# A change to a kernel

A Trainium2 kernel in Tile. Each change is traced through the code before it is run; then its result is given, and at the end why.

## The inputs

From the reference program:

~~~python
D_MODEL = 1024
BATCH = 1
SEQ = 128
DEPTH = 1
DEC_BATCH = 1
DEC_SEQ = 512
PAST_LEN = 128
GRID_W = 64
D_A = 512
NH_A = 4
DH_A = D_A // NH_A
CHUNK = 128
D_B = 512
CONV_W = 31
D_FF = 2816
FFN_CONV = 3
N_MOD = 6
SPLIT_SIZES = (D_A, D_A, D_A, D_A, NH_A, NH_A, NH_A, NH_A, 2 * D_B, D_MODEL, D_MODEL)
IN_COLS = 4 * D_A + 4 * NH_A + 2 * D_B + 2 * D_MODEL
FORGET_BIAS = 3.0
EPS = 1e-6
kernel_name = "hybrid_mlstm_conformer_dit_step"
_first_inputs = setup_inputs
_narrow_inputs = setup_inputs
~~~

The reference program's inputs, by name, type and shape:

~~~text
x_prompt: float32 [1, 128, 1024]
x_sample: float32 [1, 512, 1024]
c: float32 [1, 1024]
state_C: float32 [1, 1, 2, 4, 128, 128]
state_n: float32 [1, 1, 2, 4, 128]
state_m: float32 [1, 1, 2, 4]
c_ctx: float32 [1024]
w_ada: float32 [1, 1024, 6144]
b_ada: float32 [1, 6144]
norm1_g: float32 [1, 1024]
w_in: float32 [1, 1024, 5136]
b_in: float32 [1, 5136]
mlstm_norm_g: float32 [1, 512]
w_proj_a: float32 [1, 512, 1024]
conv_dw_w: float32 [1, 31, 512]
conv_dw_b: float32 [1, 512]
conv_ln_g: float32 [1, 512]
conv_ln_b: float32 [1, 512]
w_proj_b: float32 [1, 512, 1024]
w_out: float32 [1, 1024, 1024]
norm2_g: float32 [1, 1024]
w_up: float32 [1, 1024, 5632]
ffn_dw_w: float32 [1, 3, 3, 2816]
ffn_dw_b: float32 [1, 2816]
w_down: float32 [1, 2816, 1024]
final_norm_g: float32 [1024]
~~~

## The kernel

This version passes the check below. Parts that the changes do not touch are left out, as marked.

~~~python
from contextlib import ExitStack
import numpy as np
import concourse.bass as bass
import concourse.tile as tile
from concourse import mybir
from concourse._compat import with_exitstack
F32 = mybir.dt.float32
F32R = mybir.dt.float32r
BF16 = mybir.dt.bfloat16
AF = mybir.ActivationFunctionType
ALU = mybir.AluOpType
P = 128
D = 1024
KD = D // P
NCTX = 128
NLAT = 512
T = NCTX + NLAT
TH = T // 2
NH = 4
NCH = T // P
CONV_W = 31
PADW = 15
TF = 656
D_FF = 2816
NF = D_FF // P
NFH = NF // 2
GRID_W = 64
ROWP = GRID_W + 1
NROW = NLAT // GRID_W
GF = NCTX + 1 + NROW * ROWP
EPS = 1e-6
QS = float(P) ** -0.5
BIG = 1e30
_COLS = {}
# ... lines 35 to 41 left out
NCOLS = _n
NSEL = 128 + 128 + 4 + 8 + 8
NMASK = 2 * 128
UPS = [list(range(0, NFH + 1)), list(range(NFH + 1, NF))]
DNS = [list(range(0, NFH)), list(range(NFH, NF))]
NPRE = 2
NA = 48
NA2 = 10
def _blocks():
    b = []
    for k in range(KD):
        b += [("u", k, 0), ("u", k, 4)]
    for m in range(1, 4):
        for c in (m, m + 4):
            b += [("u", k, c) for k in range(KD)]
    for m in range(4):
        b += [("k", k, m) for k in range(KD)]
    for hf in range(2):
        for k in range(KD):
            b += [("v", k, 2 * hf), ("v", k, 2 * hf + 1)]
    b += [("g", k, 0) for k in range(KD)]
    b += [("q", k, m) for m in range(4) for k in range(KD)]
    b += [(nm, k, m) for m in range(NPRE) for nm in ("ga", "gb") for k in range(KD)]
    b += [("o", k, m) for m in range(4) for k in range(KD)]
    for m in range(8):
        if m + NPRE < 8:
            b += [(nm, k, m + NPRE) for nm in ("ga", "gb") for k in range(KD)]
        b += [("pa", k, m) for k in range(4)]
        b += [("pb", k, m) for k in range(4)]
    for m in range(8):
        b += [("wo", k, m) for k in range(KD)]
    for fs, ks in zip(UPS, DNS):
        for f in fs:
            b += [("up", k, f) for k in range(KD)]
            b += [("up", k, NF + f) for k in range(KD)]
        b += [("dn", f, m) for m in range(2) for f in ks[:-1]]
        b += [("dn", ks[-1], m) for m in range(2)]
        b += [("dn", f, m) for m in range(2, 8) for f in ks]
    return b
BLOCKS = _blocks()
GB = 8
NGRP = -(-len(BLOCKS) // GB)
class _Timed:
    def __init__(self, eng, clock, key):
        self._eng, self._clock, self._key = eng, clock, key
    def __getattr__(self, name):
        fn = getattr(self._eng, name)
        def call(*args, **kw):
            out = kw.get("out", args[0] if args else None)
            n = 1
            for d in out.shape[1:]:
                n *= d
            fast = name in ("tensor_scalar", "tensor_copy", "memset")
            self._clock.add(self._key, 70 + n / (1.92 if fast else 0.96))
            return fn(*args, **kw)
        return call
class _Order:
    def __init__(self):
        self.now = 0.0
        self.free = {}
        self.side = []
        self.bg = []
    def add(self, key, ns):
        self.free[key] = max(self.free.get(key, 0.0), self.now) + ns
    def spawn(self, gen):
        t = [self.now, gen, False]
        self.side.append(t)
        self._go(t)
        return t
    def _go(self, t):
        try:
            t[0] = self.now + 1000.0 * (next(t[1]) or 0.0)
        except StopIteration:
            t[2] = True
            self.side.remove(t)
    def step(self, ns):
        self.now += ns
        for t in list(self.side):
            if not t[2] and t[0] <= self.now:
                self._go(t)
        while self.bg and self.free.get("V", 0.0) < self.now + 600.0:
            self.bg.pop(0)()
    def finish(self, *tasks):
        for t in tasks:
            while not t[2]:
                self.now = max(self.now, t[0])
                self.step(0.0)
                if not t[2] and t[0] <= self.now:
                    self._go(t)
    def flush_bg(self):
        while self.bg:
            self.bg.pop(0)()
@with_exitstack
def tile_trunk(
    ctx: ExitStack,
    tc: tile.TileContext,
    xT: bass.AP,
    cols_d: bass.AP,
    crow_d: bass.AP,
    sel_d: bass.AP,
    mask_d: bass.AP,
# ... lines 143 to 150 left out
):
    nc = tc.nc
    od = _Order()
    V = _Timed(nc.vector, od, "V")
    S, G, PE = nc.scalar, nc.gpsimd, nc.tensor
    Q = nc.sync
    cp = ctx.enter_context(tc.tile_pool(name="cp", bufs=1))
    ap = ctx.enter_context(tc.tile_pool(name="ap", bufs=NA))
    sp = ctx.enter_context(tc.tile_pool(name="sp", bufs=3))
    wp = ctx.enter_context(tc.tile_pool(name="wp", bufs=3))
    sm = ctx.enter_context(tc.tile_pool(name="sm", bufs=2))
    mmp = ctx.enter_context(tc.tile_pool(name="mmp", bufs=2, space=bass.MemoryType.PSUM))
    psp = ctx.enter_context(tc.tile_pool(name="psp", bufs=4, space=bass.MemoryType.PSUM))
    ctx.enter_context(tc.manual_schedule())
    first = ExitStack()
    adp = first.enter_context(tc.tile_pool(name="adp", bufs=6))
    def A(shape, dt=F32, name="a"):
        return ap.tile(shape, dt, tag="A", name=name)
    def small(shape, name):
        if shape[1] >= 64:
            return A(shape, name=name)
        return sm.tile(shape, F32, tag=name, name=name)
    def mm_ps():
        return mmp.tile([P, 2, 512], F32, tag="mm", name="mm")
    def ps():
        return psp.tile([P, 512], F32, tag="ps", name="ps")
    def halves(t):
        return t[:, 0:T].rearrange("p (h n) -> p h n", h=2)
    HALF = [slice(0, TH), slice(TH, T)]
    cols = cp.tile([P, NCOLS], F32, name="cols")
    Q.dma_start(cols, cols_d)
    sel = cp.tile([P, NSEL], F32, name="sel")
    Q.dma_start(sel, sel_d)
    ident = sel[:, 0:128]
    adasel = sel[:, 128:256]
    sel8 = sel[:, 260:268]
    def col(name, i=0):
        a = _COLS[name][0] + i
        return cols[:, a:a + 1]
    def colr(name):
        a, b = _COLS[name]
        return cols[:, a:b]
# ... lines 193 to 195 left out
    def load(g):
        if g in stage or g in ready or g >= NGRP:
            return
        t = sp.tile([P, GB * P], F32, tag="st", name="wst")
        Q.dma_start(t, w_d[g])
        stage[g] = t
    def prep(g):
        if g in ready or g >= NGRP:
            return
        load(g)
        src = stage.pop(g)
        hi = wp.tile([P, GB * P], F32R, tag="wh", name="wh")
        lo = wp.tile([P, GB * P], F32R, tag="wl", name="wl")
        S.activation(hi, src, AF.Copy)
        V.tensor_sub(lo, src, hi.bitcast(F32))
        ready[g] = (hi, lo)
    state = {"g": -1}
    def W(b, width=P, ahead=True):
        g, o = divmod(bidx[b], GB)
        if ahead and g > state["g"]:
            state["g"] = g
            for gg in range(g, g + 3):
                prep(gg)
            for gg in range(g + 3, g + 5):
                load(gg)
        hi, lo = ready[g]
        return hi[:, o * P:o * P + width], lo[:, o * P:o * P + width]
    def three(out, whl, xhl, first, last):
        (wh, wl), (xh, xl) = whl, xhl
        for o, s in out:
            PE.matmul(o, lhsT=wh, rhs=xh[:, s], start=first, stop=False)
        for o, s in out:
            PE.matmul(o, lhsT=wh, rhs=xl[:, s], start=False, stop=False)
        for o, s in out:
            PE.matmul(o, lhsT=wl, rhs=xh[:, s], start=False, stop=last)
        od.step(3 * sum((s.stop - s.start) for _, s in out) / 2.4)
    def mtile(mat, m, ks, xs, pt=None, first=True, last=True):
        pt = mm_ps() if pt is None else pt
        outs = [(pt[:, h, 0:TH], HALF[h]) for h in range(2)]
        for i, k in enumerate(ks):
            three(outs, W((mat, k, m)), xs[i], first and i == 0, last and i == len(ks) - 1)
        return pt
    def split(src, name, hi=None, lo=None):
        hi = A([P, T], F32R, name + "h") if hi is None else hi
        lo = A([P, T], F32R, name + "l") if lo is None else lo
        S.activation(hi, src, AF.Copy)
        V.tensor_sub(lo, src, hi.bitcast(F32))
        return hi, lo
    ones32 = cp.tile([P, 32], F32, name="ones32")
    V.memset(ones32, 1.0)
    bgrp = T // 4
    def colsum_into(pc, tile_, n, first, last):
        for g in range(4):
            PE.matmul(pc[32 * g:32 * g + 32, 0:n], lhsT=ones32, rhs=tile_[:, g * n:(g + 1) * n],
                      start=first, stop=last, tile_position=(0, 32 * g))
        od.now += n / 0.6
    def bcast(r, n):
        out = []
        for h in range(2):
            pt = ps()
            for j in range(2):
                g = 2 * h + j
                PE.matmul(pt[:, j * n:(j + 1) * n], lhsT=sel[:, 256 + g:257 + g].to_broadcast([P, P]), rhs=r,
                          start=True, stop=True)
            out.append(pt[:, 0:2 * n])
        od.now += 4 * n / 0.6
        return out
    def rstd(src, w, scale, name):
        v = small([P, w], name + "v")
        V.tensor_scalar(v, src, scale, EPS, op0=ALU.mult, op1=ALU.add)
        y = small([P, w], name + "y")
        S.activation(y, v, AF.Ln)
        S.activation(y, y, AF.Exp, scale=-0.5)
        t = small([P, w], name + "t")
        V.tensor_mul(t, y, y)
        V.scalar_tensor_tensor(t, t, -0.5, v, op0=ALU.mult, op1=ALU.mult)
        V.scalar_tensor_tensor(y, t, 1.5, y, op0=ALU.add, op1=ALU.mult)
        return y
# ... lines 274 to 279 left out
    def ada1_load(j):
        t = [adp.tile([P, 4, 256], F32, tag="ad1", name="adst") for _ in range(2)]
        for i in range(2):
            Q.dma_start(t[i], ada1_d[j, :, 4 * i:4 * i + 4, :])
        adst[j] = t
# ... lines 285 to 287 left out
    sc_pad = cp.tile([P, KD, 32], F32, name="sc_pad")
    V.memset(sc_pad, 0.0)
    V.tensor_scalar(sc_pad[:, :, 0:2], th.rearrange("p (k c) -> p k c", c=2), 0.5, None, op0=ALU.mult)
    mods = cp.tile([P, 48, 2], F32, name="mods")
    sc1p = cp.tile([P, 8], F32, name="sc1p")
    V.tensor_scalar(sc1p, colr("b_ada")[:, 8:16], 1.0, None, op0=ALU.add)
    halfc = cp.tile([P, 40], F32, name="halfc")
    HC = {}
    o = 0
    for nm in ("b_ua", "b_ub", "b_o", "mlstm_g", "ln_g", "ln_b", "b_ga", "b_gb"):
        a, b = _COLS[nm]
        V.tensor_scalar(halfc[:, o:o + b - a], cols[:, a:b], 0.5, None, op0=ALU.mult)
        HC[nm] = o
        o += b - a
    bqs = cp.tile([P, 4], F32, name="bqs")
    V.tensor_scalar(bqs, colr("b_q"), QS, None, op0=ALU.mult)
    pc = ps()
    for j in range(KD):
        sq = A([P, T], name="sq")
        S.activation(sq, x[j], AF.Square)
        colsum_into(pc, sq, bgrp, j == 0, j == KD - 1)
    r1 = rstd(pc[:, 0:bgrp], bgrp, 1.0 / D, "rs")
    rb = bcast(r1, bgrp)
    def hcol(name, i):
        return halfc[:, HC[name] + i:HC[name] + i + 1]
    def modulate(src, sh, a1, j, name):
        for c, s in ((0, slice(0, NCTX)), (1, slice(NCTX, T))):
            V.tensor_scalar(src[:, s], src[:, s], a1[:, j, c:c + 1], sh[:, j, c:c + 1],
                            op0=ALU.mult, op1=ALU.add)
        return split(src, name)
    a1 = cp.tile([P, 8, 2], F32, name="a1")
    hs = []
    pu = [mm_ps(), mm_ps()]
    def ada1(j):
        st = adst.pop(j)
        pr = ps()
        for k in range(KD):
            g = k % 4
            PE.matmul(pr[32 * g:32 * g + 32, 0:256], lhsT=sc_pad[:, k, :], rhs=st[k // 4][:, k % 4, :],
                      start=(k < 4), stop=(k >= 4), tile_position=(0, 32 * g))
        mrow = small([P, 256], "mrow")
        S.activation(mrow, pr[:, 0:256], AF.Copy)
        return mrow
    def ada1_cols(j, mrow):
        pm = ps()
        for i in range(2):
            PE.matmul(pm[:, 128 * i:128 * i + 128], lhsT=mrow[:, 128 * i:128 * i + 128], rhs=adasel,
                      start=True, stop=True)
        V.tensor_scalar(mods[:, j, :], pm[:, 0:2], col("b_ada", j), None, op0=ALU.add)
        V.tensor_scalar(a1[:, j, :], pm[:, 128:130], sc1p[:, j:j + 1], col("norm1_g", j),
                        op0=ALU.add, op1=ALU.mult)
        for h in range(2):
            V.tensor_mul(x[j][:, HALF[h]], x[j][:, HALF[h]], rb[h])
        hs.append(modulate(x[j], mods, a1, j, "h"))
    def u0_k(j):
        for i, m in enumerate((0, 4)):
            three([(pu[i][:, h, 0:TH], HALF[h]) for h in range(2)], W(("u", j, m)), hs[j], j == 0, j == KD - 1)
    for j in range(3):
        ada1_load(j)
    for j in range(KD):
        mrow = ada1(j)
        if j > 0:
            u0_k(j - 1)
        if j + 3 < KD:
            ada1_load(j + 3)
        ada1_cols(j, mrow)
    u0_k(KD - 1)
    first.close()
    ap2 = ctx.enter_context(tc.tile_pool(name="ap2", bufs=NA2))
    def A2(shape, dt=F32, name="b"):
        return ap2.tile(shape, dt, tag="B", name=name)
    def glu(m, pa, pb):
        t = A([P, T], name="gt")
        S.activation(halves(t), pb[:, :, 0:TH], AF.Tanh, scale=0.5, bias=hcol("b_ub", m))
        y = A([P, T], name="gy")
        S.activation(halves(y), pa[:, :, 0:TH], AF.Identity, scale=0.5, bias=hcol("b_ua", m))
        g = A([P, TF], name="glu")
        G.memset(g[:, NCTX:NCTX + PADW], 0.0)
        G.memset(g[:, T + PADW:TF], 0.0)
        V.scalar_tensor_tensor(g[:, 0:NCTX], t[:, 0:NCTX], 1.0, y[:, 0:NCTX], op0=ALU.add, op1=ALU.mult)
        V.scalar_tensor_tensor(g[:, NCTX + PADW:T + PADW], t[:, NCTX:T], 1.0, y[:, NCTX:T],
                               op0=ALU.add, op1=ALU.mult)
        return g
    z = [None] * 4
    MID = CONV_W // 2
    def conv_tap(m, g, j):
        d = j - MID
        w = col("conv_w", m * CONV_W + j)
        if d == 0:
            z[m] = A([P, TF], name="z")
            V.tensor_scalar(z[m], g, w, col("conv_b", m), op0=ALU.mult, op1=ALU.add)
        else:
            a, b = max(0, -d), TF - max(0, d)
            V.scalar_tensor_tensor(z[m][:, a:b], g[:, a + d:b + d], w, z[m][:, a:b],
                                   op0=ALU.mult, op1=ALU.add)
    def add_conv(m, g):
        for j in [MID] + [j for j in range(CONV_W) if j != MID]:
            od.bg.append(lambda m=m, g=g, j=j: conv_tap(m, g, j))
    add_conv(0, glu(0, pu[0], pu[1]))
    for m in range(1, 4):
        pa = mtile("u", m, range(KD), hs)
        pb = mtile("u", m + 4, range(KD), hs)
        add_conv(m, glu(m, pa, pb))
    modp = cp.tile([P, 32, 2, 2], F32, name="modp")
    cb = []
    def ada_cond():
        for c in range(2):
            for i in range(2):
                t = A([P, 512], name="cb")
                Q.dma_start(t, crow_d[c:c + 1, 512 * i:512 * i + 512].to_broadcast([P, 512]))
                e = A([P, 512], name="cbt")
                S.activation(e, t, AF.Tanh, scale=0.5)
                V.scalar_tensor_tensor(t, e, 1.0, t, op0=ALU.add, op1=ALU.mult)
                V.tensor_scalar(t, t, 0.5, None, op0=ALU.mult)
                cb.append(t)
    adq = {}
    def ada_load(n):
        if n < 64:
            t, i = divmod(n, 2)
            st = sp.tile([P, 512], F32, tag="ad", name="ad", bufs=2)
            Q.dma_start(st, ada2_d[t, :, 512 * i:512 * i + 512])
            adq[n] = st
    def ada_tile(n, c):
        t, i = divmod(n, 2)
        if n not in adq:
            ada_load(n)
        st = adq[n]
        junk = sm.tile([P, 512], BF16, tag="junk", name="junk", bufs=1)
        V.scalar_tensor_tensor(junk, st, 1.0, cb[2 * c + i], op0=ALU.mult, op1=ALU.mult,
                               accum_out=modp[:, t, i, c:c + 1])
        if c == 1:
            adq.pop(n)
            ada_load(n + 2)
    def ada_done(a, b):
        V.tensor_add(mods[:, 16 + a:16 + b, :], modp[:, a:b, 0, :], modp[:, a:b, 1, :])
        V.tensor_add(mods[:, 16 + a:16 + b, :], mods[:, 16 + a:16 + b, :],
                     colr("b_ada")[:, 16 + a:16 + b].unsqueeze(2).to_broadcast([P, b - a, 2]))
# ... lines 425 to 437 left out
        pt = mtile("k", m, range(KD), hs)
# ... lines 439 to 441 left out
    vb = A([P, 512], name="vb")
    Q.dma_start(vb, vbias_d.to_broadcast([P, 512]))
    va = []
    for c in range(NCH):
        t = A2([P, NH, P + 1], name="v")
        G.memset(t[:, :, P:P + 1], 1.0)
        va.append(t)
    for hf in range(2):
        for c in range(NCH):
            pv = ps()
            tok = slice(c * P, (c + 1) * P)
            for k in range(KD):
                three([(pv[:, 0:256], slice(0, 256))], (hs[k][0][:, tok], hs[k][1][:, tok]),
                      W(("v", k, 2 * hf), 256, k < 4 or c == NCH - 1), k == 0, k == KD - 1)
            V.tensor_tensor(va[c][:, 2 * hf:2 * hf + 2, 0:P], pv[:, 0:256].rearrange("p (a b) -> p a b", a=2),
                            vb[:, 256 * hf:256 * hf + 256].rearrange("p (a b) -> p a b", a=2), op=ALU.add)
    pg = mtile("g", 0, range(KD), hs)
    GR = 64
    FW, BW = slice(0, 4), slice(32, 36)
    ca = cp.tile([P, NCH, P], F32, name="ca")
    ej = cp.tile([P, NCH, GR], F32, name="ej")
    decb = cp.tile([P, 8, NCH], F32, name="decb")
    ones64 = cp.tile([GR, P], F32, name="ones64")
    V.memset(ones64, 1.0)
    MR = A([P, T], F32R, name="MR")
    IR = A([P, T], F32R, name="IR")
    def gates():
# ... lines 469 to 474 left out
        S.activation(az, az, AF.Exp, scale=-1.0)
        S.activation(az, az, AF.Ln, bias=1.0)
# ... lines 477 to 486 left out
        M = A([GR, T], name="M")
# ... lines 488 to 552 left out
        pt = ps()
# ... lines 554 to 557 left out
    Ca = cp.tile([P, 8, P + 1], F32, name="Ca")
# ... lines 559 to 561 left out
    maskb = cp.tile([P, 2, 4, P], BF16, name="maskb")
    for d in range(2):
        V.tensor_copy(maskb[:, d], mk0[:, d * P:(d + 1) * P].unsqueeze(1).to_broadcast([P, 4, P]))
    identb = cp.tile([P, P], BF16, name="identb")
    V.tensor_copy(identb, ident)
    selM = cp.tile([P, 8], F32R, name="selM")
# ... lines 568 to 570 left out
        pt = mtile("q", m, range(KD), hs)
# ... lines 572 to 579 left out
    def mlstm():
        QK = []
# ... lines 582 to 600 left out
        for d in range(2):
            qp = qps[4 * d:4 * d + 4]
            E = []
# ... lines 604 to 675 left out
    def head_out():
        hA.extend((A([P, T], F32R, "hAh"), A([P, T], F32R, "hAl")) for _ in range(NH))
        rs = []
        for c in range(NCH):
            hh = hf_[c]
            ss = sm.tile([P, NH], F32, tag="ss", name="ss", bufs=NCH)
            sq = A([P, NH, P], name="hsq")
            for h in range(NH):
                S.activation(sq[:, h, :], hh[:, h, :], AF.Square, accum_out=ss[:, h:h + 1])
            rs.append(ss)
        sa = small([P, NCH, NH], "sa")
        for c in range(NCH):
            V.tensor_copy(sa[:, c, :], rs[c])
        r = rstd(sa.rearrange("p a b -> p (a b)"), NCH * NH, 1.0 / P, "hr")
        yield 2.0
        for c in range(NCH):
            hh = hf_[c]
            for h in range(NH):
                V.tensor_scalar(hh[:, h, :], hh[:, h, :], r[:, NH * c + h:NH * c + h + 1], None, op0=ALU.mult)
            yield 0.6
            pt = ps()
            for h in range(NH):
                PE.transpose(pt[:, h * P:(h + 1) * P], hh[:, h, :], ident)
            od.now += 870.0
            tok = slice(c * P, (c + 1) * P)
            for h in range(NH):
                t = A([P, P], name="ha")
                V.tensor_mul(t, pt[:, h * P:(h + 1) * P], sgo[h][:, tok])
                S.activation(hA[h][0][:, tok], t, AF.Copy)
                V.tensor_sub(hA[h][1][:, tok], t, hA[h][0][:, tok].bitcast(F32))
            yield 0.8
    nz = TF // 4
    zs = []
    def conv_norm():
        pc = ps()
        for m in range(4):
            colsum_into(pc, z[m], nz, m == 0, m == 3)
        mu = small([P, nz], "mu")
        V.tensor_scalar(mu, pc[:, 0:nz], 1.0 / 512, None, op0=ALU.mult)
        yield 0.8
        mb = bcast(mu, nz)
        pc = ps()
        for m in range(4):
            for h in range(2):
                s = slice(2 * nz * h, 2 * nz * (h + 1))
                V.tensor_sub(z[m][:, s], z[m][:, s], mb[h])
            sq = A([P, TF], name="zsq")
            S.activation(sq, z[m], AF.Square)
            yield 1.5
            colsum_into(pc, sq, nz, m == 0, m == 3)
        rz = rstd(pc[:, 0:nz], nz, 1.0 / 512, "rs")
        yield 3.0
        rb = bcast(rz, nz)
        for m in range(4):
            for h in range(2):
                s = slice(2 * nz * h, 2 * nz * (h + 1))
                V.tensor_mul(z[m][:, s], z[m][:, s], rb[h])
            V.tensor_scalar(z[m], z[m], hcol("ln_g", m), hcol("ln_b", m), op0=ALU.mult, op1=ALU.add)
            t = A([P, TF], name="zt")
            S.activation(t, z[m], AF.Tanh)
            y = A([P, T], name="zy")
            V.scalar_tensor_tensor(y[:, 0:NCTX], t[:, 0:NCTX], 1.0, z[m][:, 0:NCTX], op0=ALU.add, op1=ALU.mult)
            V.scalar_tensor_tensor(y[:, NCTX:T], t[:, NCTX + PADW:T + PADW], 1.0, z[m][:, NCTX + PADW:T + PADW],
                                   op0=ALU.add, op1=ALU.mult)
            zs.append(split(y, "z"))
            yield 1.0
    sgt = {}
    def gate_tile(nm, m):
        pt = mtile(nm, m, range(KD), hs)
        t = A([P, T], name=nm)
        S.activation(halves(t), pt[:, :, 0:TH], AF.Tanh, scale=0.5, bias=hcol("b_" + nm, m))
        sgt[nm, m] = t
    od.flush_bg()
    t_ml = od.spawn(mlstm())
    for m in range(NPRE):
        for nm in ("ga", "gb"):
            gate_tile(nm, m)
    for m in range(4):
        pt = mtile("o", m, range(KD), hs)
        t = A([P, T], name="sgo")
        S.activation(halves(t), pt[:, :, 0:TH], AF.Tanh, scale=0.5, bias=hcol("b_o", m))
        V.tensor_scalar(t, t, 1.0, hcol("mlstm_g", m), op0=ALU.add, op1=ALU.mult)
        sgo.append(t)
    od.finish(t_ml)
    t_ho = od.spawn(head_out())
    t_cn = od.spawn(conv_norm())
    mg = []
    for m in range(8):
        for mm in (m, m + NPRE) if m == 0 else (m + NPRE,):
            if mm < 8 and ("ga", mm) not in sgt:
                gate_tile("ga", mm)
                gate_tile("gb", mm)
        if m == 0:
            od.finish(t_ho, t_cn)
            ada_cond()
            for n in range(64):
                for c in range(2):
                    od.bg.append(lambda n=n, c=c: ada_tile(n, c))
                for n1, a, b in ((15, 0, 8), (47, 8, 24), (63, 24, 32)):
                    if n == n1:
                        od.bg.append(lambda a=a, b=b: ada_done(a, b))
        sg = [sgt.pop(("ga", m)), sgt.pop(("gb", m))]
        for i, (nm, src) in enumerate((("pa", hA), ("pb", zs))):
            pt = mtile(nm, m, range(4), src)
            V.scalar_tensor_tensor(halves(sg[i]), halves(sg[i]), 1.0, pt[:, :, 0:TH], op0=ALU.add, op1=ALU.mult)
        V.tensor_add(sg[0], sg[0], sg[1])
        if m < NA2 // 2:
            mg.append(split(sg[0], "mg", A2([P, T], F32R, "mgh"), A2([P, T], F32R, "mgl")))
        else:
            mg.append(split(sg[0], "mg"))
    od.flush_bg()
    g1h = cp.tile([P, 8, 2], F32, name="g1h")
    V.tensor_scalar(g1h, mods[:, 16:24, :], 0.5, None, op0=ALU.mult)
    PIECES = [(0, 0, 0, NCTX), (1, 0, NCTX, TH), (1, 1, TH, T)]
    def residual(xj, pt, gate):
        for c, h, a, b in PIECES:
            V.scalar_tensor_tensor(xj[:, a:b], pt[:, h, a - h * TH:b - h * TH], gate[:, c:c + 1], xj[:, a:b],
                                   op0=ALU.mult, op1=ALU.add)
    x2 = []
    for m in range(8):
        t = A([P, T], name="x2")
        Q.dma_start(t, xT[m])
        x2.append(t)
    pend = []
    def norm_add(m, pc):
        sq = A([P, T], name="sq2")
        S.activation(sq, x2[m], AF.Square)
        pend.append((sq, pc, m))
    def norm_flush():
        while pend:
            sq, pc, m = pend.pop(0)
            colsum_into(pc, sq, bgrp, m == 0, m == 7)
    pc2 = ps()
    for m in range(8):
        pt = mtile("wo", m, range(KD), mg)
        norm_flush()
        residual(x2[m], pt, g1h[:, m, :])
        norm_add(m, pc2)
    norm_flush()
    r2 = rstd(pc2[:, 0:bgrp], bgrp, 1.0 / D, "rs")
    rb = bcast(r2, bgrp)
    a2 = cp.tile([P, 8, 2], F32, name="a2")
    V.tensor_scalar(a2, mods[:, 32:40, :], 1.0, None, op0=ALU.add)
    V.tensor_mul(a2, a2, colr("norm2_g").unsqueeze(2).to_broadcast([P, 8, 2]))
    h2 = []
    for j in range(KD):
        t = A([P, T], name="h2")
        for h in range(2):
            V.tensor_mul(t[:, HALF[h]], x2[j][:, HALF[h]], rb[h])
        h2.append(modulate(t, mods[:, 24:32, :], a2, j, "h2"))
    gb_ = []
    for i in range(2):
        t = A([P, TF], name=f"gbuf{i}")
        G.memset(t, 0.0)
        gb_.append(t)
    g2c = mods[:, 40:48, :]
    def lat_rows(t):
        return t[:, NCTX + 1:GF].rearrange("p (r w) -> p r w", w=ROWP)
    acts = {}
    def ffn_tile(f):
        pgt = mtile("up", f, range(KD), h2)
        g = gb_[f % 2]
        S.activation(g[:, 0:NCTX], pgt[:, 0, 0:NCTX], AF.Copy)
        S.activation(lat_rows(g)[:, 0:3, 0:GRID_W], pgt[:, 0, NCTX:TH].rearrange("p (r w) -> p r w", w=GRID_W), AF.Copy)
        S.activation(lat_rows(g)[:, 3:8, 0:GRID_W], pgt[:, 1, 0:TH].rearrange("p (r w) -> p r w", w=GRID_W), AF.Copy)
        acc = A([P, TF], name="acc")
        V.tensor_scalar(acc[:, 0:GF], g[:, 0:GF], col("ffn_w", 9 * f + 4), col("ffn_b", f), op0=ALU.mult, op1=ALU.add)
        for dw in (-1, 1):
            a, b = max(0, -dw), GF - max(0, dw)
            V.scalar_tensor_tensor(acc[:, a:b], g[:, a + dw:b + dw], col("ffn_w", 9 * f + 4 + dw), acc[:, a:b],
                                   op0=ALU.mult, op1=ALU.add)
        L0 = NCTX + 1
        for dh in (-1, 1):
            for dw in (-1, 0, 1):
                off = dh * ROWP + dw
                a, b = max(L0, L0 - dh * ROWP), min(GF, GF - dh * ROWP)
                b = min(b, GF - off)
                V.scalar_tensor_tensor(acc[:, a:b], g[:, a + off:b + off], col("ffn_w", 9 * f + 4 + 3 * dh + dw),
                                       acc[:, a:b], op0=ALU.mult, op1=ALU.add)
        ge = A([P, T], name="ge")
        S.activation(ge[:, 0:NCTX], acc[:, 0:NCTX], AF.Gelu_apprx_tanh)
        S.activation(ge[:, NCTX:T].rearrange("p (r w) -> p r w", w=GRID_W), lat_rows(acc)[:, :, 0:GRID_W],
                     AF.Gelu_apprx_tanh)
        pvt = mtile("up", NF + f, range(KD), h2)
        V.tensor_mul(halves(ge), halves(ge), pvt[:, :, 0:TH])
        if f in range(0, NA2 // 2) or f in range(NFH + 1, NFH + 1 + NA2 // 2):
            acts[f] = split(ge, "act", A2([P, T], F32R, "ah"), A2([P, T], F32R, "al"))
        else:
            acts[f] = split(ge, "act")
    pc3 = None
    for hf, fs in enumerate(UPS):
        for f in fs:
            ffn_tile(f)
        ks = DNS[hf]
        if hf == 1:
            pc3 = ps()
        def down_out(m, pt):
            residual(x2[m], pt, g2c[:, m, :])
            if hf == 1:
                norm_flush()
                norm_add(m, pc3)
        pts = [mtile("dn", m, ks[:-1], [acts[f] for f in ks[:-1]], last=False) for m in range(2)]
        for m in range(2):
            mtile("dn", m, ks[-1:], [acts[ks[-1]]], pt=pts[m], first=False)
            down_out(m, pts[m])
        for m in range(2, 8):
            pt = mtile("dn", m, ks, [acts[f] for f in ks])
            down_out(m, pt)
        for f in ks:
            acts.pop(f)
    norm_flush()
    r3 = rstd(pc3[:, 0:bgrp], bgrp, 1.0 / D, "rs")
    rb = bcast(r3, bgrp)
    for j in range(KD):
        for h in range(2):
            V.scalar_tensor_tensor(x2[j][:, HALF[h]], x2[j][:, HALF[h]], col("final_g", j), rb[h],
                                   op0=ALU.mult, op1=ALU.mult)
        Q.dma_start(yT[j], x2[j])
def _columns(v):
    v = np.asarray(v)
    r = v.reshape(-1, v.shape[-1] // P, P)
    return np.transpose(r, (2, 0, 1)).reshape(P, -1)
def _layout(inputs):
    f = {k: np.asarray(v) for k, v in inputs.items()}
# ... lines 900 to 906 left out
    at = 0
    for nm, w in (("q", 512), ("k", 512), ("v", 512), ("o", 512), ("if", 4), ("ff", 4), ("ib", 4), ("fb", 4),
                  ("u", 1024), ("ga", 1024), ("gb", 1024)):
# ... lines 910 to 912 left out
    def put(name, v):
        s = _COLS[name]
        cols[:, s[0]:s[1]] = v
# ... lines 916 to 918 left out
    for nm in ("q", "k", "o", "ga", "gb"):
# ... lines 920 to 942 left out
    sel = np.zeros((P, NSEL), dt)
# ... lines 944 to 965 left out
    w_in = f["w_in"][0]
    mats = {nm: w_in[:, o[nm]] for nm in ("q", "k", "v", "o", "u", "ga", "gb")}
    wg = np.zeros((D, P), dt)
    wg[:, 0:4], wg[:, 32:36] = w_in[:, o["if"]], w_in[:, o["ib"]]
    wg[:, 64:68], wg[:, 96:100] = w_in[:, o["ff"]], w_in[:, o["fb"]]
    mats.update(g=wg, pa=f["w_proj_a"][0], pb=f["w_proj_b"][0], wo=f["w_out"][0], up=f["w_up"][0],
                dn=f["w_down"][0])
    w = np.zeros((NGRP * GB, P, P), dt)
    for i, (nm, k, m) in enumerate(BLOCKS):
        w[i] = mats[nm][k * P:(k + 1) * P, m * P:(m + 1) * P]
    a["w"] = np.ascontiguousarray(np.transpose(w.reshape(NGRP, GB, P, P), (0, 2, 1, 3))).reshape(NGRP, P, GB * P)
    C = f["state_C"][0, 0].reshape(8, P, P)
# ... lines 978 to 980 left out
_INS = ["xT", "cols", "crow", "sel", "mask", "vbias", "ada1", "ada2", "w", "cst"]
_OUTS = [("yT", (KD, P, T)), ("ocst", (P, 8, P + 1)), ("om", (64, 1))]
def kernel(**inputs):
# ... lines 984 to 988 left out
    for name in _INS:
        a = np.ascontiguousarray(lay[name])
        arrays[f"in_{name}"] = a
        args.append(nc.dram_tensor(f"in_{name}", a.shape, mybir.dt.from_np(a.dtype), kind="ExternalInput").ap())
    for name, shape in _OUTS:
        args.append(nc.dram_tensor(f"out_{name}", shape, F32, kind="ExternalOutput").ap())
# ... lines 995 to 1008 left out
~~~

## The check

Each version is built for the chip and then run in the instruction-level simulator with its race detector on. The run must end, and the outputs must be finite and agree with the reference within bounds. A version can fail by a data race, a semaphore race, a deadlock, NaN or inf, wrong values, a read of memory that it has not written, or a refusal by the build. The simulator fills memory that was never written with NaN and refuses most reads of bytes that still belong to an earlier tile. Tile gives a tile its slot at its first write; tiles of one tag take their slots in the order in which the code first writes them, while other ready work may be reordered; a deadlock over slots is found when the kernel is built.

## Change 1, to the kernel above

~~~diff
--- before.py
+++ after.py
@@ -45,38 +45,40 @@
 UPS = [list(range(0, NFH + 1)), list(range(NFH + 1, NF))]
 DNS = [list(range(0, NFH)), list(range(NFH, NF))]
 NPRE = 2
+NPOST = 1
 NA = 48
 NA2 = 10
 def _blocks():
     b = []
     for k in range(KD):
-        b += [("u", k, 0), ("u", k, 4)]
-    for m in range(1, 4):
-        for c in (m, m + 4):
-            b += [("u", k, c) for k in range(KD)]
-    for m in range(4):
-        b += [("k", k, m) for k in range(KD)]
-    for hf in range(2):
-        for k in range(KD):
-            b += [("v", k, 2 * hf), ("v", k, 2 * hf + 1)]
+        b += [("u", k, 0), ("u", k, 4), ("u", k, 1)]
+    for c in (5, 2, 6, 3, 7):
+        b += [("u", k, c) for k in range(KD)]
+    b += [("k", k, m) for m in range(4) for k in range(KD)]
+    b += [("v", k, m) for k in range(KD) for m in range(4)]
     b += [("g", k, 0) for k in range(KD)]
     b += [("q", k, m) for m in range(4) for k in range(KD)]
     b += [(nm, k, m) for m in range(NPRE) for nm in ("ga", "gb") for k in range(KD)]
     b += [("o", k, m) for m in range(4) for k in range(KD)]
     for m in range(8):
-        if m + NPRE < 8:
-            b += [(nm, k, m + NPRE) for nm in ("ga", "gb") for k in range(KD)]
+        for mm in range(NPRE, NPRE + NPOST) if m == 0 else (m + NPRE + NPOST - 1,):
+            if mm < 8:
+                b += [(nm, k, mm) for nm in ("ga", "gb") for k in range(KD)]
         b += [("pa", k, m) for k in range(4)]
         b += [("pb", k, m) for k in range(4)]
-    for m in range(8):
-        b += [("wo", k, m) for k in range(KD)]
-    for fs, ks in zip(UPS, DNS):
-        for f in fs:
+    for nm in ("woA", "woB"):
+        b += [(nm, k, m) for m in range(8) for k in range(KD)]
+    for nm in ("upA", "upB"):
+        b += [(nm, k, m) for m in (0, NF, 1) for k in range(KD)]
+    b += [("up", k, NF + 1) for k in range(KD)]
+    for i, (fs, ks) in enumerate(zip(UPS, DNS)):
+        for f in fs[2:] if i == 0 else fs:
             b += [("up", k, f) for k in range(KD)]
             b += [("up", k, NF + f) for k in range(KD)]
-        b += [("dn", f, m) for m in range(2) for f in ks[:-1]]
-        b += [("dn", ks[-1], m) for m in range(2)]
-        b += [("dn", f, m) for m in range(2, 8) for f in ks]
+        for nm, npre in (("dn", 2),) if i == 0 else (("dnA", 3), ("dnB", 0)):
+            b += [(nm, f, m) for m in range(npre) for f in ks[:-1]]
+            b += [(nm, ks[-1], m) for m in range(npre)]
+            b += [(nm, f, m) for m in range(npre, 8) for f in ks]
     return b
 BLOCKS = _blocks()
 GB = 8
@@ -120,7 +122,7 @@
             if not t[2] and t[0] <= self.now:
                 self._go(t)
         while self.bg and self.free.get("V", 0.0) < self.now + 600.0:
-            self.bg.pop(0)()
+            self.bg.pop(0)[1]()
     def finish(self, *tasks):
         for t in tasks:
             while not t[2]:
@@ -128,9 +130,11 @@
                 self.step(0.0)
                 if not t[2] and t[0] <= self.now:
                     self._go(t)
-    def flush_bg(self):
-        while self.bg:
-            self.bg.pop(0)()
+    def later(self, tag, fn):
+        self.bg.append((tag, fn))
+    def need(self, tag):
+        while any(t == tag for t, _ in self.bg):
+            self.bg.pop(0)[1]()
 @with_exitstack
 def tile_trunk(
     ctx: ExitStack,
@@ -159,8 +163,14 @@
     sp = ctx.enter_context(tc.tile_pool(name="sp", bufs=3))
     wp = ctx.enter_context(tc.tile_pool(name="wp", bufs=3))
     sm = ctx.enter_context(tc.tile_pool(name="sm", bufs=2))
-    mmp = ctx.enter_context(tc.tile_pool(name="mmp", bufs=2, space=bass.MemoryType.PSUM))
-    psp = ctx.enter_context(tc.tile_pool(name="psp", bufs=4, space=bass.MemoryType.PSUM))
+    pools = {}
+    def psum_pools(nmm, nps):
+        if pools:
+            pools["stack"].close()
+        pools["stack"] = st = ExitStack()
+        pools["mm"] = st.enter_context(tc.tile_pool(name=f"mm{nmm}", bufs=nmm, space=bass.MemoryType.PSUM))
+        pools["ps"] = st.enter_context(tc.tile_pool(name=f"ps{nps}", bufs=nps, space=bass.MemoryType.PSUM))
+    psum_pools(2, 4)
     ctx.enter_context(tc.manual_schedule())
     first = ExitStack()
     adp = first.enter_context(tc.tile_pool(name="adp", bufs=6))
@@ -171,9 +181,9 @@
             return A(shape, name=name)
         return sm.tile(shape, F32, tag=name, name=name)
     def mm_ps():
-        return mmp.tile([P, 2, 512], F32, tag="mm", name="mm")
+        return pools["mm"].tile([P, 2, 512], F32, tag="mm", name="mm")
     def ps():
-        return psp.tile([P, 512], F32, tag="ps", name="ps")
+        return pools["ps"].tile([P, 512], F32, tag="ps", name="ps")
     def halves(t):
         return t[:, 0:T].rearrange("p (h n) -> p h n", h=2)
     HALF = [slice(0, TH), slice(TH, T)]
@@ -210,9 +220,9 @@
         V.tensor_sub(lo, src, hi.bitcast(F32))
         ready[g] = (hi, lo)
     state = {"g": -1}
-    def W(b, width=P, ahead=True):
+    def W(b, width=P):
         g, o = divmod(bidx[b], GB)
-        if ahead and g > state["g"]:
+        if g > state["g"]:
             state["g"] = g
             for gg in range(g, g + 3):
                 prep(gg)
@@ -301,13 +311,15 @@
         o += b - a
     bqs = cp.tile([P, 4], F32, name="bqs")
     V.tensor_scalar(bqs, colr("b_q"), QS, None, op0=ALU.mult)
+    for j in range(3):
+        ada1_load(j)
+        load(j)
     pc = ps()
     for j in range(KD):
         sq = A([P, T], name="sq")
         S.activation(sq, x[j], AF.Square)
         colsum_into(pc, sq, bgrp, j == 0, j == KD - 1)
     r1 = rstd(pc[:, 0:bgrp], bgrp, 1.0 / D, "rs")
-    rb = bcast(r1, bgrp)
     def hcol(name, i):
         return halfc[:, HC[name] + i:HC[name] + i + 1]
     def modulate(src, sh, a1, j, name):
@@ -317,7 +329,6 @@
         return split(src, name)
     a1 = cp.tile([P, 8, 2], F32, name="a1")
     hs = []
-    pu = [mm_ps(), mm_ps()]
     def ada1(j):
         st = adst.pop(j)
         pr = ps()
@@ -336,31 +347,47 @@
         V.tensor_scalar(mods[:, j, :], pm[:, 0:2], col("b_ada", j), None, op0=ALU.add)
         V.tensor_scalar(a1[:, j, :], pm[:, 128:130], sc1p[:, j:j + 1], col("norm1_g", j),
                         op0=ALU.add, op1=ALU.mult)
-        for h in range(2):
-            V.tensor_mul(x[j][:, HALF[h]], x[j][:, HALF[h]], rb[h])
+        V.tensor_mul(x[j], x[j], rbs)
         hs.append(modulate(x[j], mods, a1, j, "h"))
     def u0_k(j):
-        for i, m in enumerate((0, 4)):
-            three([(pu[i][:, h, 0:TH], HALF[h]) for h in range(2)], W(("u", j, m)), hs[j], j == 0, j == KD - 1)
-    for j in range(3):
-        ada1_load(j)
-    for j in range(KD):
-        mrow = ada1(j)
-        if j > 0:
-            u0_k(j - 1)
+        for i, m in enumerate((0, 4, 1)):
+            three([(pu[i][h], HALF[h]) for h in range(2)], W(("u", j, m)), hs[j], j == 0, j == KD - 1)
+    mrows = []
+    for j in range(KD + 2):
+        if j < KD:
+            mrows.append(ada1(j))
+        if j == 0:
+            rb = bcast(r1, bgrp)
+            rbs = A([P, T], name="rbs")
+            for h in range(2):
+                S.activation(rbs[:, HALF[h]], rb[h], AF.Copy)
+            pu = [mm_ps(), mm_ps()]
+            pu = [[t[:, h, 0:TH] for h in range(2)] for t in pu] + [[ps()[:, 0:TH] for h in range(2)]]
+        if 0 < j <= KD:
+            ada1_cols(j - 1, mrows[j - 1])
+        if j >= 2:
+            u0_k(j - 2)
         if j + 3 < KD:
             ada1_load(j + 3)
-        ada1_cols(j, mrow)
-    u0_k(KD - 1)
     first.close()
     ap2 = ctx.enter_context(tc.tile_pool(name="ap2", bufs=NA2))
     def A2(shape, dt=F32, name="b"):
         return ap2.tile(shape, dt, tag="B", name=name)
-    def glu(m, pa, pb):
+    def glu_a(m, pa):
+        y = A([P, T], name="gy")
+        if isinstance(pa, list):
+            for h in range(2):
+                S.activation(y[:, HALF[h]], pa[h], AF.Identity, scale=0.5, bias=hcol("b_ua", m))
+        else:
+            S.activation(halves(y), pa[:, :, 0:TH], AF.Identity, scale=0.5, bias=hcol("b_ua", m))
+        return y
+    def glu_b(m, y, pb):
         t = A([P, T], name="gt")
-        S.activation(halves(t), pb[:, :, 0:TH], AF.Tanh, scale=0.5, bias=hcol("b_ub", m))
-        y = A([P, T], name="gy")
-        S.activation(halves(y), pa[:, :, 0:TH], AF.Identity, scale=0.5, bias=hcol("b_ua", m))
+        if isinstance(pb, list):
+            for h in range(2):
+                S.activation(t[:, HALF[h]], pb[h], AF.Tanh, scale=0.5, bias=hcol("b_ub", m))
+        else:
+            S.activation(halves(t), pb[:, :, 0:TH], AF.Tanh, scale=0.5, bias=hcol("b_ub", m))
         g = A([P, TF], name="glu")
         G.memset(g[:, NCTX:NCTX + PADW], 0.0)
         G.memset(g[:, T + PADW:TF], 0.0)
@@ -382,12 +409,14 @@
                                    op0=ALU.mult, op1=ALU.add)
     def add_conv(m, g):
         for j in [MID] + [j for j in range(CONV_W) if j != MID]:
-            od.bg.append(lambda m=m, g=g, j=j: conv_tap(m, g, j))
-    add_conv(0, glu(0, pu[0], pu[1]))
+            od.later("conv", lambda m=m, g=g, j=j: conv_tap(m, g, j))
+    y0 = glu_a(0, pu[0])
+    y1 = glu_a(1, pu[2])
+    add_conv(0, glu_b(0, y0, pu[1]))
     for m in range(1, 4):
-        pa = mtile("u", m, range(KD), hs)
+        y = y1 if m == 1 else glu_a(m, mtile("u", m, range(KD), hs))
         pb = mtile("u", m + 4, range(KD), hs)
-        add_conv(m, glu(m, pa, pb))
+        add_conv(m, glu_b(m, y, pb))
     modp = cp.tile([P, 32, 2, 2], F32, name="modp")
     cb = []
     def ada_cond():
@@ -446,15 +475,16 @@
         t = A2([P, NH, P + 1], name="v")
         G.memset(t[:, :, P:P + 1], 1.0)
         va.append(t)
-    for hf in range(2):
+    pv = [mm_ps(), mm_ps()]
+    pv = [pv[c // 2][:, c % 2, :] for c in range(4)] + [ps()]
+    for k in range(KD):
+        w = W(("v", k, 0), 512)
         for c in range(NCH):
-            pv = ps()
             tok = slice(c * P, (c + 1) * P)
-            for k in range(KD):
-                three([(pv[:, 0:256], slice(0, 256))], (hs[k][0][:, tok], hs[k][1][:, tok]),
-                      W(("v", k, 2 * hf), 256, k < 4 or c == NCH - 1), k == 0, k == KD - 1)
-            V.tensor_tensor(va[c][:, 2 * hf:2 * hf + 2, 0:P], pv[:, 0:256].rearrange("p (a b) -> p a b", a=2),
-                            vb[:, 256 * hf:256 * hf + 256].rearrange("p (a b) -> p a b", a=2), op=ALU.add)
+            three([(pv[c], slice(0, 512))], (hs[k][0][:, tok], hs[k][1][:, tok]), w, k == 0, k == KD - 1)
+    for c in range(NCH):
+        V.tensor_tensor(va[c][:, :, 0:P], pv[c].rearrange("p (a b) -> p a b", a=NH),
+                        vb.rearrange("p (a b) -> p a b", a=NH), op=ALU.add)
     pg = mtile("g", 0, range(KD), hs)
     GR = 64
     FW, BW = slice(0, 4), slice(32, 36)
@@ -745,7 +775,6 @@
         t = A([P, T], name=nm)
         S.activation(halves(t), pt[:, :, 0:TH], AF.Tanh, scale=0.5, bias=hcol("b_" + nm, m))
         sgt[nm, m] = t
-    od.flush_bg()
     t_ml = od.spawn(mlstm())
     for m in range(NPRE):
         for nm in ("ga", "gb"):
@@ -757,39 +786,41 @@
         V.tensor_scalar(t, t, 1.0, hcol("mlstm_g", m), op0=ALU.add, op1=ALU.mult)
         sgo.append(t)
     od.finish(t_ml)
+    od.need("conv")
     t_ho = od.spawn(head_out())
     t_cn = od.spawn(conv_norm())
     mg = []
     for m in range(8):
-        for mm in (m, m + NPRE) if m == 0 else (m + NPRE,):
-            if mm < 8 and ("ga", mm) not in sgt:
+        for mm in range(NPRE, NPRE + NPOST) if m == 0 else (m + NPRE + NPOST - 1,):
+            if mm < 8:
                 gate_tile("ga", mm)
                 gate_tile("gb", mm)
         if m == 0:
             od.finish(t_ho, t_cn)
+            psum_pools(3, 2)
             ada_cond()
             for n in range(64):
+                tag = ("g1", "m2", "m2", "g2")[n // 16]
                 for c in range(2):
-                    od.bg.append(lambda n=n, c=c: ada_tile(n, c))
+                    od.later(tag, lambda n=n, c=c: ada_tile(n, c))
                 for n1, a, b in ((15, 0, 8), (47, 8, 24), (63, 24, 32)):
                     if n == n1:
-                        od.bg.append(lambda a=a, b=b: ada_done(a, b))
+                        od.later(tag, lambda a=a, b=b: ada_done(a, b))
         sg = [sgt.pop(("ga", m)), sgt.pop(("gb", m))]
         for i, (nm, src) in enumerate((("pa", hA), ("pb", zs))):
             pt = mtile(nm, m, range(4), src)
             V.scalar_tensor_tensor(halves(sg[i]), halves(sg[i]), 1.0, pt[:, :, 0:TH], op0=ALU.add, op1=ALU.mult)
         V.tensor_add(sg[0], sg[0], sg[1])
-        if m < NA2 // 2:
-            mg.append(split(sg[0], "mg", A2([P, T], F32R, "mgh"), A2([P, T], F32R, "mgl")))
-        else:
-            mg.append(split(sg[0], "mg"))
-    od.flush_bg()
-    g1h = cp.tile([P, 8, 2], F32, name="g1h")
-    V.tensor_scalar(g1h, mods[:, 16:24, :], 0.5, None, op0=ALU.mult)
-    PIECES = [(0, 0, 0, NCTX), (1, 0, NCTX, TH), (1, 1, TH, T)]
-    def residual(xj, pt, gate):
-        for c, h, a, b in PIECES:
-            V.scalar_tensor_tensor(xj[:, a:b], pt[:, h, a - h * TH:b - h * TH], gate[:, c:c + 1], xj[:, a:b],
+        mg.append(split(sg[0], "mg"))
+    PIECES = [[(0, 0, NCTX), (1, NCTX, TH)], [(1, TH, T)]]
+    def mhalf(mat, m, ks, xs, h, pt=None, first=True, last=True):
+        pt = mm_ps()[:, h, 0:TH] if pt is None else pt
+        for i, k in enumerate(ks):
+            three([(pt, HALF[h])], W((mat, k, m)), xs[i], first and i == 0, last and i == len(ks) - 1)
+        return pt
+    def residual(xj, pt, gate, h):
+        for c, a, b in PIECES[h]:
+            V.scalar_tensor_tensor(xj[:, a:b], pt[:, a - h * TH:b - h * TH], gate[:, c:c + 1], xj[:, a:b],
                                    op0=ALU.mult, op1=ALU.add)
     x2 = []
     for m in range(8):
@@ -797,32 +828,60 @@
         Q.dma_start(t, xT[m])
         x2.append(t)
     pend = []
-    def norm_add(m, pc):
-        sq = A([P, T], name="sq2")
-        S.activation(sq, x2[m], AF.Square)
+    hgrp = TH // 4
+    def norm_add(m, h, pc):
+        sq = A([P, TH], name="sq2")
+        S.activation(sq, x2[m][:, HALF[h]], AF.Square)
         pend.append((sq, pc, m))
     def norm_flush():
         while pend:
             sq, pc, m = pend.pop(0)
-            colsum_into(pc, sq, bgrp, m == 0, m == 7)
-    pc2 = ps()
-    for m in range(8):
-        pt = mtile("wo", m, range(KD), mg)
+            colsum_into(pc, sq, hgrp, m == 0, m == 7)
+    def bcast_half(r):
+        pt = ps()
+        for g in range(4):
+            PE.matmul(pt[:, g * hgrp:(g + 1) * hgrp], lhsT=sel[:, 256 + g:257 + g].to_broadcast([P, P]), rhs=r,
+                      start=True, stop=True)
+        od.now += 4 * hgrp / 0.6
+        return pt[:, 0:TH]
+    a2 = cp.tile([P, 8, 2], F32, name="a2")
+    h2 = []
+    def norm2(h, pc):
+        if h == 0:
+            od.need("m2")
+            V.tensor_scalar(a2, mods[:, 32:40, :], 1.0, None, op0=ALU.add)
+            V.tensor_mul(a2, a2, colr("norm2_g").unsqueeze(2).to_broadcast([P, 8, 2]))
+            for j in range(KD):
+                h2.append((A([P, T], F32R, "h2h"), A([P, T], F32R, "h2l")))
+        r2 = rstd(pc[:, 0:hgrp], hgrp, 1.0 / D, "rs")
+        yield 3.0
+        rb = bcast_half(r2)
+        s = HALF[h]
+        for j in range(KD):
+            t = A([P, TH], name="h2")
+            V.tensor_mul(t, x2[j][:, s], rb)
+            for c, a, b in PIECES[h]:
+                V.tensor_scalar(t[:, a - h * TH:b - h * TH], t[:, a - h * TH:b - h * TH], a2[:, j, c:c + 1],
+                                mods[:, 24 + j, c:c + 1], op0=ALU.mult, op1=ALU.add)
+            S.activation(h2[j][0][:, s], t, AF.Copy)
+            V.tensor_sub(h2[j][1][:, s], t, h2[j][0][:, s].bitcast(F32))
+            yield 0.5
+    od.need("g1")
+    g1h = cp.tile([P, 8, 2], F32, name="g1h")
+    V.tensor_scalar(g1h, mods[:, 16:24, :], 0.5, None, op0=ALU.mult)
+    t_n2 = []
+    for h in range(2):
+        pc2 = None
+        for m in range(8):
+            pt = mhalf(("woA", "woB")[h], m, range(KD), mg, h)
+            if m == 0:
+                pc2 = ps()
+            norm_flush()
+            residual(x2[m], pt, g1h[:, m, :], h)
+            norm_add(m, h, pc2)
         norm_flush()
-        residual(x2[m], pt, g1h[:, m, :])
-        norm_add(m, pc2)
-    norm_flush()
-    r2 = rstd(pc2[:, 0:bgrp], bgrp, 1.0 / D, "rs")
-    rb = bcast(r2, bgrp)
-    a2 = cp.tile([P, 8, 2], F32, name="a2")
-    V.tensor_scalar(a2, mods[:, 32:40, :], 1.0, None, op0=ALU.add)
-    V.tensor_mul(a2, a2, colr("norm2_g").unsqueeze(2).to_broadcast([P, 8, 2]))
-    h2 = []
-    for j in range(KD):
-        t = A([P, T], name="h2")
-        for h in range(2):
-            V.tensor_mul(t[:, HALF[h]], x2[j][:, HALF[h]], rb[h])
-        h2.append(modulate(t, mods[:, 24:32, :], a2, j, "h2"))
+        t_n2.append(od.spawn(norm2(h, pc2)))
+    od.finish(t_n2[0])
     gb_ = []
     for i in range(2):
         t = A([P, TF], name=f"gbuf{i}")
@@ -832,8 +891,7 @@
     def lat_rows(t):
         return t[:, NCTX + 1:GF].rearrange("p (r w) -> p r w", w=ROWP)
     acts = {}
-    def ffn_tile(f):
-        pgt = mtile("up", f, range(KD), h2)
+    def ffn_gate(f, pgt):
         g = gb_[f % 2]
         S.activation(g[:, 0:NCTX], pgt[:, 0, 0:NCTX], AF.Copy)
         S.activation(lat_rows(g)[:, 0:3, 0:GRID_W], pgt[:, 0, NCTX:TH].rearrange("p (r w) -> p r w", w=GRID_W), AF.Copy)
@@ -856,41 +914,75 @@
         S.activation(ge[:, 0:NCTX], acc[:, 0:NCTX], AF.Gelu_apprx_tanh)
         S.activation(ge[:, NCTX:T].rearrange("p (r w) -> p r w", w=GRID_W), lat_rows(acc)[:, :, 0:GRID_W],
                      AF.Gelu_apprx_tanh)
-        pvt = mtile("up", NF + f, range(KD), h2)
+        return ge
+    def ffn_act(f, ge, pvt):
         V.tensor_mul(halves(ge), halves(ge), pvt[:, :, 0:TH])
         if f in range(0, NA2 // 2) or f in range(NFH + 1, NFH + 1 + NA2 // 2):
             acts[f] = split(ge, "act", A2([P, T], F32R, "ah"), A2([P, T], F32R, "al"))
         else:
             acts[f] = split(ge, "act")
-    pc3 = None
-    for hf, fs in enumerate(UPS):
-        for f in fs:
-            ffn_tile(f)
-        ks = DNS[hf]
-        if hf == 1:
-            pc3 = ps()
-        def down_out(m, pt):
-            residual(x2[m], pt, g2c[:, m, :])
-            if hf == 1:
-                norm_flush()
-                norm_add(m, pc3)
-        pts = [mtile("dn", m, ks[:-1], [acts[f] for f in ks[:-1]], last=False) for m in range(2)]
-        for m in range(2):
-            mtile("dn", m, ks[-1:], [acts[ks[-1]]], pt=pts[m], first=False)
-            down_out(m, pts[m])
-        for m in range(2, 8):
+    def ffn_tile(f):
+        ge = ffn_gate(f, mtile("up", f, range(KD), h2))
+        ffn_act(f, ge, mtile("up", NF + f, range(KD), h2))
+    first3 = [0, NF, 1]
+    pts = [mm_ps() for _ in first3]
+    for h in range(2):
+        if h == 1:
+            od.finish(t_n2[1])
+        for pt, m in zip(pts, first3):
+            mhalf(("upA", "upB")[h], m, range(KD), h2, h, pt=pt[:, h, 0:TH])
+            if h == 1 and m == 0:
+                ge0 = ffn_gate(0, pt)
+            if h == 1 and m == NF:
+                ffn_act(0, ge0, pt)
+    ge1 = ffn_gate(1, pts[2])
+    ffn_act(1, ge1, mtile("up", NF + 1, range(KD), h2))
+    for f in UPS[0][2:]:
+        ffn_tile(f)
+    ks = DNS[0]
+    pts = [mtile("dn", m, ks[:-1], [acts[f] for f in ks[:-1]], last=False) for m in range(2)]
+    od.need("g2")
+    for m in range(8):
+        if m < 2:
+            pt = mtile("dn", m, ks[-1:], [acts[ks[-1]]], pt=pts[m], first=False)
+        else:
             pt = mtile("dn", m, ks, [acts[f] for f in ks])
-            down_out(m, pt)
-        for f in ks:
-            acts.pop(f)
-    norm_flush()
-    r3 = rstd(pc3[:, 0:bgrp], bgrp, 1.0 / D, "rs")
-    rb = bcast(r3, bgrp)
-    for j in range(KD):
         for h in range(2):
-            V.scalar_tensor_tensor(x2[j][:, HALF[h]], x2[j][:, HALF[h]], col("final_g", j), rb[h],
-                                   op0=ALU.mult, op1=ALU.mult)
-        Q.dma_start(yT[j], x2[j])
+            residual(x2[m], pt[:, h, 0:TH], g2c[:, m, :], h)
+    for f in ks:
+        acts.pop(f)
+    for f in UPS[1]:
+        ffn_tile(f)
+    ks = DNS[1]
+    def final(h, pc):
+        r3 = rstd(pc[:, 0:hgrp], hgrp, 1.0 / D, "rs")
+        yield 3.0
+        rb = bcast_half(r3)
+        s = HALF[h]
+        for j in range(KD):
+            V.scalar_tensor_tensor(x2[j][:, s], x2[j][:, s], col("final_g", j), rb, op0=ALU.mult, op1=ALU.mult)
+            Q.dma_start(yT[j, :, s], x2[j][:, s])
+            if h == 0:
+                yield 0.5
+    for h in range(2):
+        mat = ("dnA", "dnB")[h]
+        pc3 = None
+        npre = 3 if h == 0 else 0
+        pts = [mhalf(mat, m, ks[:-1], [acts[f] for f in ks[:-1]], h, last=False) for m in range(npre)]
+        for m in range(8):
+            if m < npre:
+                pt = mhalf(mat, m, ks[-1:], [acts[ks[-1]]], h, pt=pts[m], first=False)
+            else:
+                pt = mhalf(mat, m, ks, [acts[f] for f in ks], h)
+            if m == 0:
+                pc3 = ps()
+            norm_flush()
+            residual(x2[m], pt, g2c[:, m, :], h)
+            norm_add(m, h, pc3)
+        norm_flush()
+        t_f = od.spawn(final(h, pc3))
+    od.finish(t_f)
+    pools["stack"].close()
 def _columns(v):
     v = np.asarray(v)
     r = v.reshape(-1, v.shape[-1] // P, P)
@@ -968,8 +1060,10 @@
     wg = np.zeros((D, P), dt)
     wg[:, 0:4], wg[:, 32:36] = w_in[:, o["if"]], w_in[:, o["ib"]]
     wg[:, 64:68], wg[:, 96:100] = w_in[:, o["ff"]], w_in[:, o["fb"]]
-    mats.update(g=wg, pa=f["w_proj_a"][0], pb=f["w_proj_b"][0], wo=f["w_out"][0], up=f["w_up"][0],
-                dn=f["w_down"][0])
+    for nm, key in (("wo", "w_out"), ("up", "w_up"), ("dn", "w_down")):
+        for half in ("", "A", "B"):
+            mats[nm + half] = f[key][0]
+    mats.update(g=wg, pa=f["w_proj_a"][0], pb=f["w_proj_b"][0])
     w = np.zeros((NGRP * GB, P, P), dt)
     for i, (nm, k, m) in enumerate(BLOCKS):
         w[i] = mats[nm][k * P:(k + 1) * P, m * P:(m + 1) * P]
~~~

### Trace

1. Hunks in order.
- `_blocks`: new order for u, v; new names woA/woB, upA/upB, dnA/dnB.
- `_Order`: tagged background list with `later` and `need`.
- PSUM pools become reopenable: 2 mm + 4 ps, later 3 mm + 2 ps.
- `W` loses `ahead`.
- Prologue: `rbs` copy, `pu` holds three products, one in two ps tiles; `ada1` runs ahead.
- `glu` is split into `glu_a` and `glu_b`.
- v: five accumulators of 512 columns.
- `flush_bg` before `mlstm` is dropped; `need("conv")` comes after it.
- Gates use `NPOST`; `ada_tile` calls carry tags g1, m2, g2.
- `mg` always uses `split(sg[0], "mg")`, tag A; the A2 branch is removed. `NA = 48` stays.
- wo, norm2, FFN start, last down and final work by halves.
- `mats` gains the A/B names.

2. Does the weight order still match its use? u takes 24 + 40 = 64 blocks, k takes 32, so v starts at block 96, group 12, offset 0. Each k of v occupies four blocks at offset 0 or 4, and `W(("v", k, 0), 512)` stays inside one group. `u0_k` asks for (0, 4, 1), as listed. Gates: m=0 takes mm=2, m=1 takes 3, m=5 takes 7, in both places. dnA has a prefix of 3 and dnB of 0, as in the loop. upA/upB list (0, NF, 1), then up NF+1, then `fs[2:]`. All agree.

3. Are the PSUM totals legal? First phase: 2·2 + 4 = 8 banks. Second: 3·2 + 2 = 8. In the prologue `pu` takes both mm tiles and two ps tiles; two ps slots remain for `pr` and `pm`, after the `rb` tiles are copied to `rbs`. v uses two mm tiles (four banks) plus one ps; each 512-column fp32 output fills one bank, the limit in the Trainium skill's PSUM page. The bank count fits.

4. Can the ps pair in the second phase block? `pc2` of half 0 is read by `rstd` as soon as `norm2` is spawned. `bcast_half` takes the other slot. The second `pc2` is first written in `norm_flush` at m=1 and reuses the first slot, already read. The order closes.

5. Are modulation values ready? n 0..15 covers t 0..7 (g1), 16..47 covers 8..23 (m2), 48..63 covers 24..31 (g2). `need("g1")` precedes `g1h`, `need("m2")` precedes `a2` and mods 24..39, and `need("g2")` precedes the residual with `g2c`. `need("conv")` precedes `conv_norm`. No early read.

6. Does moving `mg` into tag A fit in 48 slots? Long-lived A tiles in the merge loop:
- `hs`: 8 pairs = 16, needed until gate 7 at m=5.
- `hA`: 4 pairs = 8, read by every `pa`.
- `zs`: 4 pairs = 8, read by every `pb`.
- `cb`: 4, read by every background `ada_tile` up to n=63.

That makes 36. Gates live during trip m are those of m, m+1 and m+2: 6 tiles while m ≤ 5. `mg` holds 2m tiles before the trip's split.

7. Trips by hand. m=0: 36 + 6 + 0 = 42; the add releases gb0, hi and lo bring 43, then ga0 goes, leaving 42. m=1: two gates give 44; the split peaks at 45. m=2: gates give 46, split peaks at 47, leaving 46. m=3: gates for mm=5 give 36 + 6 + 6 = 48, exactly full. `V.tensor_add(sg[0], sg[0], sg[1])` lets gb3 go: 47. `S.activation(hi, src, AF.Copy)` takes slot 48. `V.tensor_sub(lo, src, hi.bitcast(F32))` needs slot 49 for `lo`, while its own source `sg[0]` is still held until that same instruction has read it.

8. Is `cb` perhaps released by then? The background list holds 128 `ada_tile` calls, each charged 70 + 512/0.96 = 603 ns on V. It is filled at m=0 after that trip's gates. PE time until the m=3 split: pa and pb of m=0 are 8 blocks · 800 ns = 6.4 µs; trips 1, 2 and 3 are 24 blocks = 19.2 µs each; total 64 µs. Even an otherwise idle V would admit only about 107 calls under `self.free.get("V", 0.0) < self.now + 600.0`. The weight `tensor_sub` (1137 ns per group) and the merge operations cut this to about 70. Each n pair uses both i and both c, so all four `cb` tiles have later readers.

9. Can another tile make room? `hs` waits for gates 6 and 7, traced at m=4 and m=5. `hA` and `zs` wait for products of m=4..7. `mg` waits for woA. ga4, gb4, ga5, gb5 wait for their own trips. The remaining `ada_tile` calls, which would free `cb`, are traced after this `tensor_sub` on the same Vector engine, and the body runs under `tc.manual_schedule()`, so the written order holds. Every possible release lies behind the blocked instruction.

10. Would the earlier code meet the same limit? There, `if m < NA2 // 2` sent m=0..4 to A2, ten slots. At m=3 it held 36 + 6 = 42; at m=5, 42 plus the new pair. The removed branch was what kept the total below 48. Left-out lines in `mlstm` and `gates` could only add live A tiles, not subtract from the 48 counted here.

11. Remaining places, briefly. The final loop's second half has no yields after the first 3.0, and `od.finish(t_f)` completes it; half 0 finishes in the meantime. `x2[j][:, s]` is stored by halves into disjoint columns of `yT`. `rbs` and half-width `sq2` are fully written before being read. `mhalf` banks are separate for h=0 and h=1. The left-out lines of `_layout` are not decisive.

12. Weighing. Order, banks and modulation reads close. The slot demand of 49 at the m=3 split does not, and does not depend on data or on simulator timing. A cycle over slots should be reported when the kernel is built, before any value exists. The residual doubt is whether the scheduler could move the remaining `ada_tile` work forward and free `cb`.

Verdict before the run: it deadlocks (chance of passing: 10 in 100).

### Result

The version deadlocked.

~~~text
DeadlockException: Deadlock detected!
Tile mgl_4024 (needed by I-4026, InstTensorTensor from kernel.py::98) is waiting for a slot of tag 'A' of pool 'ap' (bufs=48); all of that tag's slots are held by cb_3271, cb_3277, cb_3283, cb_3289, ga_3413, ga_3630, ga_3861, gb_3707, gb_3940, hAh_2850, hAh_2852, hAh_2854, hAh_2856, hAl_2851, hAl_2853, hAl_2855, hAl_2857, hh_247, hh_274, hh_335, hh_380, hh_431, hh_472, hh_513, hh_549, hl_248, hl_275, hl_336, hl_381, hl_432, hl_473, hl_514, hl_550, mgh_3354, mgh_3559, mgh_3790, mgh_4023, mgl_3355, mgl_3560, mgl_3791, zh_3164, zh_3203, zh_3227, zh_3251, zl_3165, zl_3204, zl_3228, zl_3252.
Tile ad_4074 (needed by I-4075, InstDMACopy from kernel.py::437) is waiting for a slot of tag 'ad' (without tag= or offset=, a tile's tag is its name) of pool 'sp' (bufs=2); all of that tag's slots are held by ad_4001, ad_4019.
If the tiles on a line above must be live at the same time, raise bufs= for their tag or give some of them another tag.
  line 1089, in kernel: with tile.TileContext(nc) as tc:
~~~

## Why change 1 failed

Another version passed the same check. Against the failing version:

~~~diff
--- before.py
+++ after.py
@@ -45,7 +45,7 @@
 UPS = [list(range(0, NFH + 1)), list(range(NFH + 1, NF))]
 DNS = [list(range(0, NFH)), list(range(NFH, NF))]
 NPRE = 2
-NPOST = 1
+NPOST = 2
 NA = 48
 NA2 = 10
 def _blocks():
@@ -811,7 +811,10 @@
             pt = mtile(nm, m, range(4), src)
             V.scalar_tensor_tensor(halves(sg[i]), halves(sg[i]), 1.0, pt[:, :, 0:TH], op0=ALU.add, op1=ALU.mult)
         V.tensor_add(sg[0], sg[0], sg[1])
-        mg.append(split(sg[0], "mg"))
+        if m < NA2 // 2:
+            mg.append(split(sg[0], "mg", A2([P, T], F32R, "mgh"), A2([P, T], F32R, "mgl")))
+        else:
+            mg.append(split(sg[0], "mg"))
     PIECES = [[(0, 0, NCTX), (1, NCTX, TH)], [(1, TH, T)]]
     def mhalf(mat, m, ks, xs, h, pt=None, first=True, last=True):
         pt = mm_ps()[:, h, 0:TH] if pt is None else pt
~~~

The message reports 49 tiles wanted from tag `A`, which has `NA = 48` slots. The change replaced the `A2` branch with `mg.append(split(sg[0], "mg"))`, so every `mg` pair now draws on `A`.

At the m=3 split the named holders are 16 `hh`/`hl`, 8 `hAh`/`hAl`, 8 `zh`/`zl`, 4 `cb`, 3 `ga`, 2 `gb`, 4 `mgh` and 3 `mgl`. That makes 48.

`mgl_4024` is first written by `V.tensor_sub(lo, src, hi.bitcast(F32))`, whose source is a held `ga`. The other holders have readers written later: gates 6 and 7, the remaining `pa`/`pb`, `woA`, and queued `ada_tile` calls. No slot can come free. The `ad_4074` line is likely a knock-on, since both `ad` holders await `ada_tile` reads behind the blocked Vector instruction. The rule of slots taken at first write in code order comes from the check's text, and the message agrees with it: `mgl_4024` is wanted by I-4026, the instruction that first writes it.

The restored `if m < NA2 // 2:` branch cures this by putting the first five pairs in the ten `ap2` slots. `NPOST = 2` is no cure. It keeps four gate pairs live, giving 36 + 8 = 44 before a split, which fits only because the first five `mg` pairs left `A`: with `mg` in `A`, the m=2 split would already want 48 - 1 + 2 = 49. Gate 7 then runs at m=4, so `hs` is done before the m=5 pair enters `A`.

On a chip. The build stops while the instructions are being ordered, so no program exists and nothing reaches a chip.

The trace in hindsight. The forecast was right. Steps 6 to 9 decided it: 36 long-lived tiles, 48 at m=3, and `lo` needing a 49th. The message's list matches tile for tile.

Step 10 is false in "at m=5, 42 plus the new pair". By that split gate 7 has been computed and the 16 `hs` tiles are free, so 26 are held, 25 after the add, and 27 with the pair.

The result settles the closing doubt: the remaining `ada_tile` work was not moved forward, and all four `cb` tiles are among the holders. Step 8's "about 70" is an estimate whose exact value was not run. Step 10's remark on left-out `mlstm` and `gates` lines was a guess; no tile of theirs appears among the holders.

To carry over. When a change moves long-lived tiles from one tag to another, count that tag's live tiles trip by trip at each first write, including sources still being read and operands of work queued for later.
